# A change to a kernel

A Trainium2 kernel in Tile. Each change is traced through the code before it is run; then its result is given, and at the end why.

## The reference

~~~python
import jax
import jax.numpy as jnp
from jax import lax
import numpy as np
D_MODEL = 2048
BATCH = 1
SEQ = 512
DEPTH = 1
GRID_W = 64
N_MIXERS = 2
N_NA_LAYERS = (DEPTH + N_MIXERS - 1) // N_MIXERS
N_MLA_LAYERS = DEPTH // N_MIXERS
RMS_EPS = 1e-6
NA_HEADS = 16
NA_HEAD_DIM = 128
NA_WIDTH = NA_HEADS * NA_HEAD_DIM
NA_KH_MAX = 8
NA_KW = 16
MLA_HEADS = 16
Q_LORA_RANK = 512
KV_LORA_RANK = 512
QK_NOPE_DIM = 128
QK_ROPE_DIM = 64
QK_HEAD_DIM = QK_NOPE_DIM + QK_ROPE_DIM
V_HEAD_DIM = 128
MLA_WIDTH = MLA_HEADS * V_HEAD_DIM
MLA_IN_DIM = Q_LORA_RANK + KV_LORA_RANK + QK_ROPE_DIM + MLA_WIDTH
ROPE_THETA = 10000.0
Q_BLOCK = 128
kernel_name = "hybrid_na_mla_sandwich_encoder"
def rms_norm(x, g):
    xf = x.astype(jnp.float32)
    y = xf * lax.rsqrt(jnp.mean(xf * xf, axis=-1, keepdims=True) + RMS_EPS)
    return (y * g.astype(jnp.float32)).astype(x.dtype)
def rope_tables(length):
    inv_freq = 1.0 / (ROPE_THETA ** (jnp.arange(0, QK_ROPE_DIM, 2, dtype=jnp.float32) / QK_ROPE_DIM))
    ang = jnp.arange(length, dtype=jnp.float32)[:, None] * inv_freq[None, :]
    return jnp.cos(ang), jnp.sin(ang)
def apply_rope(x, cos, sin):
    xf = x.astype(jnp.float32)
    x1, x2 = xf[..., 0::2], xf[..., 1::2]
    c, s = cos[None, :, None, :], sin[None, :, None, :]
    out = jnp.stack([x1 * c - x2 * s, x1 * s + x2 * c], axis=-1)
    return out.reshape(x.shape).astype(x.dtype)
def neighbourhood_attention(q, k, v, rpb):
    B, L, H, Dh = q.shape
    rows = L // GRID_W
    kh = min(NA_KH_MAX, rows)
    kw = NA_KW
    qg = q.reshape(B, rows, GRID_W, H, Dh)
    kg = k.reshape(B, rows, GRID_W, H, Dh)
    vg = v.reshape(B, rows, GRID_W, H, Dh)
    col = jnp.arange(GRID_W)
    col_start = jnp.clip(col - kw // 2, 0, GRID_W - kw)
    col_idx = col_start[:, None] + jnp.arange(kw)[None, :]
    dc = col_idx - col[:, None] + (kw - 1)
    scale = Dh ** -0.5
    def one_row(r):
        row_start = jnp.clip(r - kh // 2, 0, rows - kh)
        k_rows = lax.dynamic_slice_in_dim(kg, row_start, kh, axis=1)
        v_rows = lax.dynamic_slice_in_dim(vg, row_start, kh, axis=1)
        k_nb = jnp.take(k_rows, col_idx, axis=2)
        v_nb = jnp.take(v_rows, col_idx, axis=2)
        q_r = lax.dynamic_index_in_dim(qg, r, axis=1, keepdims=False)
        s = jnp.einsum('bqhd,bxqyhd->bhqxy', q_r, k_nb).astype(jnp.float32) * scale
        dr = row_start + jnp.arange(kh) - r + (NA_KH_MAX - 1)
        bias = rpb[:, dr[None, :, None], dc[:, None, :]]
        s = s + bias[None].astype(jnp.float32)
        p = jax.nn.softmax(s.reshape(B, H, GRID_W, kh * kw), axis=-1)
        p = p.reshape(B, H, GRID_W, kh, kw).astype(v.dtype)
        return jnp.einsum('bhqxy,bxqyhd->bqhd', p, v_nb)
    out = lax.map(one_row, jnp.arange(rows))
    return jnp.transpose(out, (1, 0, 2, 3, 4)).reshape(B, L, H * Dh)
def dense_attention(q, k, v, scale):
    B, L, H, Dq = q.shape
    Dv = v.shape[-1]
    nb = L // Q_BLOCK
    qb = jnp.transpose(q.reshape(B, nb, Q_BLOCK, H, Dq), (1, 0, 2, 3, 4))
    def one_block(qi):
        s = jnp.einsum('bqhd,bkhd->bhqk', qi, k).astype(jnp.float32) * scale
        p = jax.nn.softmax(s, axis=-1).astype(v.dtype)
        return jnp.einsum('bhqk,bkhd->bqhd', p, v)
    o = lax.map(one_block, qb)
    return jnp.transpose(o, (1, 0, 2, 3, 4)).reshape(B, L, H * Dv)
def na_mixer(h, w_in, rpb):
    B, L, _ = h.shape
    q, k, v, z = jnp.split(h @ w_in, 4, axis=-1)
    shp = (B, L, NA_HEADS, NA_HEAD_DIM)
    o = neighbourhood_attention(q.reshape(shp), k.reshape(shp), v.reshape(shp), rpb)
    return o, z
def mla_mixer(h, w_in, q_norm, w_q_b, kv_norm, w_kv_b):
    B, L, _ = h.shape
    splits = [Q_LORA_RANK, Q_LORA_RANK + KV_LORA_RANK, Q_LORA_RANK + KV_LORA_RANK + QK_ROPE_DIM]
    c_q, c_kv, k_rope, z = jnp.split(h @ w_in, splits, axis=-1)
    q = (rms_norm(c_q, q_norm) @ w_q_b).reshape(B, L, MLA_HEADS, QK_HEAD_DIM)
    kv = (rms_norm(c_kv, kv_norm) @ w_kv_b).reshape(B, L, MLA_HEADS, QK_NOPE_DIM + V_HEAD_DIM)
    cos, sin = rope_tables(L)
    q = jnp.concatenate([q[..., :QK_NOPE_DIM], apply_rope(q[..., QK_NOPE_DIM:], cos, sin)], axis=-1)
    k_r = apply_rope(k_rope[:, :, None, :], cos, sin)
    k = jnp.concatenate([kv[..., :QK_NOPE_DIM],
                         jnp.broadcast_to(k_r, (B, L, MLA_HEADS, QK_ROPE_DIM))], axis=-1)
    v = kv[..., QK_NOPE_DIM:]
    o = dense_attention(q, k, v, QK_HEAD_DIM ** -0.5)
    return o, z
def setup_inputs(seed: int = 0) -> dict:
    key = jax.random.key(seed)
    ks = jax.random.split(key, 13)
    def w(k, shape, fan_in):
        return jax.random.normal(k, shape, jnp.float32) * fan_in ** -0.5
    def gain(k, shape):
        return 1.0 + 0.05 * jax.random.normal(k, shape, jnp.float32)
    return {
        "x": jax.random.normal(ks[0], (BATCH, SEQ, D_MODEL), jnp.float32),
        "norm_pre": gain(ks[1], (DEPTH, D_MODEL)),
        "norm_post": gain(ks[2], (DEPTH, D_MODEL)),
        "na_w_in": w(ks[3], (N_NA_LAYERS, D_MODEL, 4 * NA_WIDTH), D_MODEL),
        "na_rpb": 0.1 * jax.random.normal(ks[4], (N_NA_LAYERS, NA_HEADS, 2 * NA_KH_MAX - 1, 2 * NA_KW - 1), jnp.float32),
        "na_w_out": w(ks[5], (N_NA_LAYERS, NA_WIDTH, D_MODEL), NA_WIDTH),
        "mla_w_in": w(ks[6], (N_MLA_LAYERS, D_MODEL, MLA_IN_DIM), D_MODEL),
        "mla_q_norm": gain(ks[7], (N_MLA_LAYERS, Q_LORA_RANK)),
        "mla_w_q_b": w(ks[8], (N_MLA_LAYERS, Q_LORA_RANK, MLA_HEADS * QK_HEAD_DIM), Q_LORA_RANK),
        "mla_kv_norm": gain(ks[9], (N_MLA_LAYERS, KV_LORA_RANK)),
        "mla_w_kv_b": w(ks[10], (N_MLA_LAYERS, KV_LORA_RANK, MLA_HEADS * (QK_NOPE_DIM + V_HEAD_DIM)), KV_LORA_RANK),
        "mla_w_out": w(ks[11], (N_MLA_LAYERS, MLA_WIDTH, D_MODEL), MLA_WIDTH),
    }
def reference(x, norm_pre, norm_post, na_w_in, na_rpb, na_w_out, mla_w_in, mla_q_norm,
              mla_w_q_b, mla_kv_norm, mla_w_kv_b, mla_w_out):
    for i in range(DEPTH):
        h = rms_norm(x, norm_pre[i])
        j = i // N_MIXERS
        if i % N_MIXERS == 0:
            o, z = na_mixer(h, na_w_in[j], na_rpb[j])
            w_out = na_w_out[j]
        else:
            o, z = mla_mixer(h, mla_w_in[j], mla_q_norm[j], mla_w_q_b[j], mla_kv_norm[j], mla_w_kv_b[j])
            w_out = mla_w_out[j]
        y = (o * jax.nn.silu(z)) @ w_out
        x = x + rms_norm(y, norm_post[i])
    return x
_drawn_inputs = setup_inputs
def setup_inputs(seed=0):
    import zlib
    import numpy as np
    out = dict(_drawn_inputs(seed))
    spreads = {}
    factors = {}
    for name, (base, spread) in spreads.items():
        noise = np.random.default_rng([zlib.crc32(name.encode()), seed]).standard_normal(out[name].shape)
        drawn = base * np.exp(spread * noise) if base else spread * noise
        out[name] = jnp.asarray(drawn.astype(out[name].dtype))
    for name, factor in factors.items():
        out[name] = (out[name] * factor).astype(out[name].dtype)
    return out
~~~

## The kernel

This version passes the check below.

~~~python
from contextlib import ExitStack
import numpy as np
import concourse.bass as bass
import concourse.tile as tile
from concourse import mybir
from concourse._compat import with_exitstack
from concourse.masks import make_identity
F32 = mybir.dt.float32
F32R = mybir.dt.float32r
AF = mybir.ActivationFunctionType
ALU = mybir.AluOpType
P = 128
D = 2048
L = 512
GRID_W = 64
ROWS = L // GRID_W
HEADS = 16
HD = 128
KW = 16
KT = D // P
EPS = 1e-6
SCALE = HD ** -0.5
NEG = -1.0e30
CK = 2
TBL = 48
@with_exitstack
def na_block(ctx: ExitStack, tc: tile.TileContext, xT, x, gpre, gpost, w_in, w_out, rpb, mask, out):
    nc = tc.nc
    PSUM = bass.MemoryType.PSUM
    cp = ctx.enter_context(tc.tile_pool(name="cp", bufs=1))
    wp = ctx.enter_context(tc.tile_pool(name="wp", bufs=3))
    hp = ctx.enter_context(tc.tile_pool(name="hp", bufs=KT))
    ap = ctx.enter_context(tc.tile_pool(name="ap", bufs=2))
    sp = ctx.enter_context(tc.tile_pool(name="sp", bufs=2))
    pm = ctx.enter_context(tc.tile_pool(name="pm", bufs=1, space=PSUM))
    px = ctx.enter_context(tc.tile_pool(name="px", bufs=1, space=PSUM))
    def big(name, dt=F32):
        return ap.tile([P, L], dt, tag="big", name=name, bufs=15)
    gcol = cp.tile([P, KT], F32, name="gcol")
    nc.scalar.dma_start(gcol, gpre)
    ident = cp.tile([P, P], F32, name="ident")
    make_identity(nc, ident)
    ones = cp.tile([P, P], F32, name="ones")
    nc.gpsimd.memset(ones, 1.0)
    mhalf = cp.tile([P, 4], F32, name="mhalf")
    nc.gpsimd.memset(mhalf, -0.5)
    mask_sb = cp.tile([P, 3, 256], F32, name="mask_sb")
    nc.gpsimd.dma_start(mask_sb, mask)
    rstd_b = cp.tile([P, L], F32, name="rstd_b")
    edge = {}
    for par in range(2):
        edge[par, 0] = cp.tile([P, 256], F32, name=f"p0_{par}")
        nc.gpsimd.memset(edge[par, 0][:, 0:64], 0.0)
        edge[par, 3] = cp.tile([P, 256], F32, name=f"p3_{par}")
        nc.gpsimd.memset(edge[par, 3][:, 192:256], 0.0)
    def load_bias(h):
        raw = sp.tile([P, 7 * TBL + 32], F32, tag="braw", name=f"braw{h}")
        src = bass.AP(rpb.tensor, rpb.offset + h * 15 * TBL, [[1, 16], [TBL, 8], [1, 7 * TBL + 32]])
        nc.gpsimd.dma_start(raw, src)
        bm = sp.tile([P, 3, 256], F32, tag="bm", name=f"bm{h}")
        rev = bass.AP(raw.tensor, raw.offset + 7 * TBL + 31, [raw.ap[0], [-1, 32], [-TBL, 8]])
        for i in range(3):
            nc.vector.tensor_tensor(
                bm[:, i, :].rearrange("p (a b) -> p a b", b=8),
                rev,
                mask_sb[:, i, :].rearrange("p (a b) -> p a b", b=8),
                ALU.add,
            )
        return bm
    def load_w(src, n, name):
        raw = wp.tile([P, CK, L], F32, tag="raw", name=f"raw_{name}")
        nc.sync.dma_start(raw[:, :n, :], src)
        return raw
    def split_w(raw, n, name):
        hi = wp.tile([P, CK, L], F32R, tag="hi", name=f"hi_{name}")
        lo = wp.tile([P, CK, L], F32R, tag="lo", name=f"lo_{name}")
        nc.scalar.copy(hi[:, :n, :], raw[:, :n, :])
        nc.vector.tensor_tensor(lo[:, :n, :], raw[:, :n, :], hi[:, :n, :].bitcast(F32), ALU.subtract)
        return hi, lo
    def split(src, name, alloc=None):
        alloc = alloc or (lambda nm: big(nm, F32R))
        hi, lo = alloc(f"{name}h"), alloc(f"{name}l")
        nc.scalar.copy(hi, src)
        nc.vector.tensor_tensor(lo, src, hi.bitcast(F32), ALU.subtract)
        return hi, lo
    def mm3(o, a, b, start, stop):
        ah, al = a
        bh, bl = b
        nc.tensor.matmul(o, ah, bh, start=start, stop=False)
        nc.tensor.matmul(o, ah, bl, start=False, stop=False)
        nc.tensor.matmul(o, al, bh, start=False, stop=stop)
    hT = []
    acc = ap.tile([P, L], F32, tag="acc", name="acc", bufs=1)
    def take_x(raw, k0, n):
        for j in range(n):
            k = k0 + j
            hi = hp.tile([P, L], F32R, tag="hi", name=f"hth{k}")
            lo = hp.tile([P, L], F32R, tag="lo", name=f"htl{k}")
            nc.scalar.activation(hi, raw[:, j, :], AF.Copy, scale=gcol[:, k : k + 1])
            nc.vector.scalar_tensor_tensor(
                lo, raw[:, j, :], gcol[:, k : k + 1], hi.bitcast(F32), ALU.mult, ALU.subtract
            )
            hT.append((hi, lo))
    def square_x(raw, k0, n):
        for j in range(n):
            if k0 + j == 0:
                nc.scalar.activation(acc, raw[:, j, :], AF.Square)
            else:
                sq = big(f"sq{k0 + j}")
                nc.scalar.activation(sq, raw[:, j, :], AF.Square)
                nc.vector.tensor_tensor(acc, acc, sq, ALU.add)
    def finish_rstd():
        pc = px.tile([P, 4], F32, tag="T", name="pc")
        for t in range(4):
            nc.tensor.matmul(pc[:, t : t + 1], acc[:, t * P : (t + 1) * P], ones[:, 0:1], start=True, stop=True)
        ms = cp.tile([P, 4], F32, name="ms")
        nc.vector.tensor_scalar(ms, pc, 1.0 / D, EPS, ALU.mult, ALU.add)
        rc = cp.tile([P, 4], F32, name="rc")
        nc.gpsimd.tensor_tensor(rc, ms, mhalf, ALU.pow)
        dg = big("dg")
        for t in range(4):
            nc.vector.tensor_scalar(dg[:, t * P : (t + 1) * P], ident, rc[:, t : t + 1], None, ALU.mult)
        pb = px.tile([P, L], F32, tag="O", name="pb")
        nc.tensor.matmul(pb, ones, dg, start=True, stop=True)
        nc.scalar.copy(rstd_b, pb)
    g_raw = []
    def evac_q(ps, h):
        q = big(f"q{h}")
        nc.vector.scalar_tensor_tensor(q, ps, SCALE, rstd_b, ALU.mult, ALU.mult)
        return split(q, f"q{h}")
    def evac_k(ps, h):
        k = big(f"k{h}")
        nc.vector.tensor_tensor(k, ps, rstd_b, ALU.mult)
        return split(k, f"k{h}")
    def evac_v(ps, h):
        v = big(f"v{h}")
        nc.vector.tensor_tensor(v[:, 64:], ps[:, : L - 64], rstd_b[:, : L - 64], ALU.mult)
        nc.vector.tensor_tensor(v[:, :64], ps[:, L - 64 :], rstd_b[:, L - 64 :], ALU.mult)
        return v
    def evac_z(ps, h):
        z = big(f"z{h}")
        nc.vector.tensor_tensor(z, ps, rstd_b, ALU.mult)
        return z
    def gate(z, h):
        e = big(f"e{h}")
        nc.scalar.activation(e, z, AF.Exp, scale=-1.0)
        nc.vector.tensor_scalar(e, e, 1.0, None, ALU.add)
        nc.vector.reciprocal(e, e)
        nc.vector.tensor_tensor(z, z, e, ALU.mult)
    WIN = {0: (0, 64), 1: (64, 256), 2: (192, 0), 3: (256, 192)}
    VALID = {0: (64, 256), 1: (0, 256), 2: (0, 256), 3: (0, 192)}
    def scores(st):
        h = st["h"]
        qh, ql = st["q"]
        kh, kl = st["k"]
        st["s"] = {}
        for a, order in ((0, (0, 1)), (1, (3, 2))):
            s = px.tile([P, L], F32, tag="S", name=f"s{h}_{a}", bufs=2)
            for i in order:
                tok, col = WIN[i]
                mm3(
                    s[:, col : col + 256],
                    (qh[:, i * P : (i + 1) * P], ql[:, i * P : (i + 1) * P]),
                    (kh[:, tok : tok + 256], kl[:, tok : tok + 256]),
                    True,
                    True,
                )
            st["s"][a] = s
    def softmax(st):
        h, bm = st["h"], st["bm"]
        mx = sp.tile([P, 4], F32, tag="mx", name=f"mx{h}")
        sm = sp.tile([P, 4], F32, tag="sm", name=f"sm{h}")
        tt = {}
        for i in (0, 1, 3, 2):
            a = i // 2
            s = st["s"][a]
            lo, hi = VALID[i]
            base = 256 * (i % 2)
            t = sp.tile([P, 256], F32, tag="t", name=f"t{h}_{i}", bufs=4)
            nc.vector.tensor_tensor_reduce(
                out=t[:, lo:hi],
                in0=s[:, base + lo : base + hi],
                in1=bm[:, (0, 1, 1, 2)[i], lo:hi],
                op0=ALU.add,
                op1=ALU.max,
                scale=1.0,
                scalar=-3.0e38,
                accum_out=mx[:, i : i + 1],
            )
            tt[i] = t
        nm = sp.tile([P, 4], F32, tag="nm", name=f"nm{h}")
        nc.vector.tensor_scalar(nm, mx, -1.0, None, ALU.mult)
        st["p"] = {}
        for i in range(4):
            lo, hi = VALID[i]
            if i in (0, 3):
                p = edge[h % 2, i]
            else:
                p = sp.tile([P, 256], F32, tag=f"p{i}", name=f"p{h}_{i}")
            nc.scalar.activation(
                p[:, lo:hi], tt[i][:, lo:hi], AF.Exp, bias=nm[:, i : i + 1], accum_out=sm[:, i : i + 1]
            )
            st["p"][i] = p
        rs = sp.tile([P, 4], F32, tag="rs", name=f"rs{h}")
        nc.vector.reciprocal(rs, sm)
        for i in range(4):
            lo, hi = VALID[i]
            p = st["p"][i]
            nc.vector.tensor_scalar(p[:, lo:hi], p[:, lo:hi], rs[:, i : i + 1], None, ALU.mult)
    def v_tiles(st):
        h, v = st["h"], st["vT"]
        pt = px.tile([P, L], F32, tag="T", name=f"vt{h}")
        for j in range(4):
            nc.tensor.transpose(pt[:, j * P : (j + 1) * P], v[:, j * P : (j + 1) * P], ident)
        st["v"] = split(pt, f"vv{h}")
    def p_tiles(st, a):
        h, p = st["h"], st["p"]
        src = (((0, 0), (3, 1), (0, 1), (1, 0)), ((1, 1), (2, 0), (2, 1), (3, 0)))[a]
        pt = px.tile([P, L], F32, tag="T", name=f"pt{h}_{a}")
        for j, (i, half) in enumerate(src):
            nc.tensor.transpose(pt[:, j * P : (j + 1) * P], p[i][:, half * P : (half + 1) * P], ident)
        st["pt", a] = split(pt, f"pt{h}_{a}")
    def pv(st):
        h = st["h"]
        vh, vl = st["v"]
        o = px.tile([P, L], F32, tag="O", name=f"o{h}")
        first = True
        for j, a, half, dst in (
            (0, 0, 0, bass.AP(o.tensor, o.offset, [o.ap[0], [3 * P, 2], [1, P]])),
            (2, 1, 0, o[:, P : 3 * P]),
            (1, 0, 1, o[:, 0 : 2 * P]),
            (3, 1, 1, o[:, 2 * P : 4 * P]),
        ):
            ph, pl = st["pt", a]
            v = (vh[:, j * P : (j + 1) * P], vl[:, j * P : (j + 1) * P])
            m = slice(half * 256, half * 256 + 256)
            for n, (l, r) in enumerate(((v[0], ph), (v[0], pl), (v[1], ph))):
                rr = r[:, m]
                if j == 0:
                    rr = rr.rearrange("p (a b) -> p a b", b=P)
                nc.tensor.matmul(dst, l, rr, start=first, stop=(j == 3 and n == 2), skip_group_check=True)
                first = False
        g = ap.tile([P, L], F32, tag="g", name=f"g{h}", bufs=HEADS)
        nc.vector.tensor_tensor(g, o, st["z"], ALU.mult)
        g_raw.append(g)
    state = None
    hooks = {
        0: lambda st: (v_tiles(st), scores(st), softmax(st), gate(st["z"], st["h"])),
        3: lambda st: p_tiles(st, 0),
        4: lambda st: p_tiles(st, 1),
        6: pv,
    }
    for h in range(HEADS):
        if h == 0:
            plan = [1, 1] + [CK] * ((KT - 2) // CK)
        else:
            plan = [CK] * (KT // CK)
        banks = [pm.tile([P, L], F32, tag=f"u{u}", name=f"u{u}_{h}") for u in range(4)]
        st = {"h": h}
        k0 = 0
        xs = []
        for c, n in enumerate(plan):
            if h == 0:
                xr = wp.tile([P, CK, L], F32, tag="raw", name=f"xr{c}")
                nc.sync.dma_start(xr[:, :n, :], xT[k0 : k0 + n].rearrange("k p t -> p k t"))
                take_x(xr, k0, n)
            raw = load_w(w_in[h, k0 : k0 + n].rearrange("k p c -> p k c"), n, f"{h}_{c}")
            if c == 2:
                st["bm"] = load_bias(h)
            hi, lo = split_w(raw, n, f"{h}_{c}")
            if h == 0:
                square_x(xr, k0, n)
            for u in range(4):
                cs = slice(u * P, (u + 1) * P)
                for j in range(n):
                    k = k0 + j
                    mm3(banks[u], (hi[:, j, cs], lo[:, j, cs]), hT[k], k == 0, k == KT - 1)
            k0 += n
            if state is not None and c in hooks:
                hooks[c](state)
        if h == 0:
            finish_rstd()
        st["q"] = evac_q(banks[0], h)
        st["k"] = evac_k(banks[1], h)
        st["vT"] = evac_v(banks[2], h)
        st["z"] = evac_z(banks[3], h)
        state = st
    g_split = []
    def split_g(h):
        g_split.append(
            split(
                g_raw[h],
                f"g{h}",
                lambda nm: hp.tile([P, L], F32R, tag="hi" if nm.endswith("h") else "lo", name=f"s{nm}"),
            )
        )
    for h in range(HEADS - 1):
        split_g(h)
    ss = [cp.tile([P, 4], F32, name=f"ss{t}") for t in range(4)]
    yg = {}
    gp = []
    out_v = out.rearrange("(r c) d -> c r d", c=GRID_W)
    x_v = x.rearrange("(r c) d -> c r d", c=GRID_W)
    xres = {}
    for n in range(4):
        banks = [pm.tile([P, L], F32, tag=f"u{t}", name=f"y{t}_{n}") for t in range(4)]
        ns = slice(n * L, (n + 1) * L)
        gb = big(f"gpost{n}")
        nc.gpsimd.dma_start(gb, gpost[ns].partition_broadcast(P))
        for c in range(KT // CK):
            k0 = c * CK
            raw = load_w(w_out[k0 * P : (k0 + CK) * P, ns].rearrange("(k p) c -> p k c", p=P), CK, f"o{n}_{c}")
            hi, lo = split_w(raw, CK, f"o{n}_{c}")
            if n == 0 and c == 7:
                split_g(HEADS - 1)
            for t in range(4):
                ts = slice(t * P, (t + 1) * P)
                for j in range(CK):
                    k = k0 + j
                    gh, gl = g_split[k]
                    mm3(banks[t], (gh[:, ts], gl[:, ts]), (hi[:, j, :], lo[:, j, :]), k == 0, k == KT - 1)
            if n == 0 and c in hooks:
                hooks[c](state)
        for t in range(4):
            sq = big(f"ysq{n}_{t}")
            nc.scalar.activation(sq, banks[t], AF.Square, accum_out=ss[t][:, n : n + 1])
            y = ap.tile([P, L], F32, tag="g", name=f"yg{n}_{t}", bufs=HEADS)
            nc.vector.tensor_tensor(y, banks[t], gb, ALU.mult)
            yg[n, t] = y
    for t in range(4):
        tot = cp.tile([P, 1], F32, name=f"tot{t}")
        nc.vector.reduce_sum(tot, ss[t], axis=mybir.AxisListType.X)
        ms = cp.tile([P, 1], F32, name=f"yms{t}")
        nc.vector.tensor_scalar(ms, tot, 1.0 / D, EPS, ALU.mult, ALU.add)
        rc = cp.tile([P, 1], F32, name=f"yrc{t}")
        nc.gpsimd.tensor_tensor(rc, ms, mhalf[:, 0:1], ALU.pow)
        for n in range(4):
            ns = slice(n * L, (n + 1) * L)
            xr = big(f"xres{t}_{n}")
            nc.sync.dma_start(xr, x_v[16 * t : 16 * t + 16, :, ns])
            nc.vector.scalar_tensor_tensor(xr, yg[n, t], rc, xr, ALU.mult, ALU.add)
            nc.sync.dma_start(out_v[16 * t : 16 * t + 16, :, ns], xr)
def _mask():
    m = np.full((P, 3, GRID_W // 2, ROWS), NEG, np.float32)
    for typ, i in ((0, 0), (1, 1), (2, 3)):
        for c in range(16):
            col = 16 * i + c
            lo = min(max(col - KW // 2, 0), GRID_W - KW)
            for kc in range(32):
                key = 16 * i - 8 + kc
                if lo <= key < lo + KW and 0 <= key < GRID_W:
                    m[c * ROWS : (c + 1) * ROWS, typ, kc, :] = 0.0
    return np.ascontiguousarray(m.reshape(P, 3, 256))
def kernel(x, norm_pre, norm_post, na_w_in, na_rpb, na_w_out, **unused):
    import concourse.bacc as bacc
    from concourse.bass_utils import run_bass_kernel_spmd
    x2 = np.asarray(x).reshape(L, D)
    xT = x2.reshape(ROWS, GRID_W, KT, P).transpose(2, 3, 1, 0).reshape(KT, P, L)
    gpre = np.asarray(norm_pre)[0].reshape(KT, P).T
    w_in = np.asarray(na_w_in)[0].reshape(KT, P, 4, HEADS, HD).transpose(3, 0, 1, 2, 4).reshape(HEADS, KT, P, 4 * HD)
    rpb = np.pad(np.asarray(na_rpb)[0][:, ::-1, ::-1], ((0, 0), (0, 0), (8, TBL - 39)))
    feeds = {
        "xT": xT,
        "x": x2,
        "gpre": gpre,
        "gpost": np.asarray(norm_post)[0],
        "w_in": w_in,
        "w_out": np.asarray(na_w_out)[0],
        "rpb": rpb,
        "mask": _mask(),
    }
    feeds = {k: np.ascontiguousarray(v) for k, v in feeds.items()}
    nc = bacc.Bacc("TRN2", target_bir_lowering=False, num_devices=1)
    aps = {k: nc.dram_tensor(f"in_{k}", v.shape, mybir.dt.from_np(v.dtype), kind="ExternalInput").ap() for k, v in feeds.items()}
    out = nc.dram_tensor("out", (L, D), F32, kind="ExternalOutput").ap()
    with tile.TileContext(nc) as tc:
        na_block(tc, *(aps[k] for k in ("xT", "x", "gpre", "gpost", "w_in", "w_out", "rpb", "mask")), out)
    r = run_bass_kernel_spmd(nc, [{f"in_{k}": v for k, v in feeds.items()}], core_ids=[0])
    return r.results[0]["out"].reshape(1, L, D)
~~~

## The check

Each version is built for the chip and then run in the instruction-level simulator with its race detector on. The run must end, and the outputs must be finite and agree with the reference within bounds. A version can fail by a data race, a semaphore race, a deadlock, NaN or inf, wrong values, a read of memory that it has not written, or a refusal by the build. The simulator fills memory that was never written with NaN and refuses most reads of bytes that still belong to an earlier tile. Tile gives a tile its slot at its first write; tiles of one tag take their slots in the order in which the code first writes them, while other ready work may be reordered; a deadlock over slots is found when the kernel is built.

## Change 1, to the kernel above

~~~diff
--- before.py
+++ after.py
@@ -23,6 +23,15 @@
 NEG = -1.0e30
 CK = 2
 TBL = 48
+NBIG = 26
+WARM = 12
+SHIFT = P // 2
+STEPS = (
+    (("q", 0), ("k", 0), ("z", 0), ("q", 1)),
+    None,
+    (("k", 1), ("z", 1), ("q", 2), ("k", 2)),
+    (("z", 2), ("q", 3), ("k", 3), ("z", 3)),
+)
 @with_exitstack
 def na_block(ctx: ExitStack, tc: tile.TileContext, xT, x, gpre, gpost, w_in, w_out, rpb, mask, out):
     nc = tc.nc
@@ -35,26 +44,17 @@
     pm = ctx.enter_context(tc.tile_pool(name="pm", bufs=1, space=PSUM))
     px = ctx.enter_context(tc.tile_pool(name="px", bufs=1, space=PSUM))
     def big(name, dt=F32):
-        return ap.tile([P, L], dt, tag="big", name=name, bufs=15)
+        return ap.tile([P, L], dt, tag="big", name=name, bufs=NBIG)
+    nc.scalar.preload_act_table_set("exp_and_others")
+    ones = cp.tile([P, P], F32, name="ones")
+    nc.vector.memset(ones, 1.0)
     gcol = cp.tile([P, KT], F32, name="gcol")
-    nc.scalar.dma_start(gcol, gpre)
-    ident = cp.tile([P, P], F32, name="ident")
-    make_identity(nc, ident)
-    ones = cp.tile([P, P], F32, name="ones")
-    nc.gpsimd.memset(ones, 1.0)
-    mhalf = cp.tile([P, 4], F32, name="mhalf")
-    nc.gpsimd.memset(mhalf, -0.5)
-    mask_sb = cp.tile([P, 3, 256], F32, name="mask_sb")
-    nc.gpsimd.dma_start(mask_sb, mask)
-    rstd_b = cp.tile([P, L], F32, name="rstd_b")
-    edge = {}
-    for par in range(2):
-        edge[par, 0] = cp.tile([P, 256], F32, name=f"p0_{par}")
-        nc.gpsimd.memset(edge[par, 0][:, 0:64], 0.0)
-        edge[par, 3] = cp.tile([P, 256], F32, name=f"p3_{par}")
-        nc.gpsimd.memset(edge[par, 3][:, 192:256], 0.0)
+    nc.gpsimd.dma_start(gcol, gpre)
+    warm = px.tile([P, P], F32, tag="T", name="warm")
+    for i in range(WARM):
+        nc.tensor.matmul(warm, ones, ones, start=True, stop=True)
     def load_bias(h):
-        raw = sp.tile([P, 7 * TBL + 32], F32, tag="braw", name=f"braw{h}")
+        raw = sp.tile([P, 7 * TBL + 32], F32, tag="braw", name=f"braw{h}", bufs=1)
         src = bass.AP(rpb.tensor, rpb.offset + h * 15 * TBL, [[1, 16], [TBL, 8], [1, 7 * TBL + 32]])
         nc.gpsimd.dma_start(raw, src)
         bm = sp.tile([P, 3, 256], F32, tag="bm", name=f"bm{h}")
@@ -89,59 +89,62 @@
         nc.tensor.matmul(o, ah, bh, start=start, stop=False)
         nc.tensor.matmul(o, ah, bl, start=False, stop=False)
         nc.tensor.matmul(o, al, bh, start=False, stop=stop)
-    hT = []
-    acc = ap.tile([P, L], F32, tag="acc", name="acc", bufs=1)
-    def take_x(raw, k0, n):
-        for j in range(n):
-            k = k0 + j
-            hi = hp.tile([P, L], F32R, tag="hi", name=f"hth{k}")
-            lo = hp.tile([P, L], F32R, tag="lo", name=f"htl{k}")
-            nc.scalar.activation(hi, raw[:, j, :], AF.Copy, scale=gcol[:, k : k + 1])
-            nc.vector.scalar_tensor_tensor(
-                lo, raw[:, j, :], gcol[:, k : k + 1], hi.bitcast(F32), ALU.mult, ALU.subtract
-            )
-            hT.append((hi, lo))
-    def square_x(raw, k0, n):
-        for j in range(n):
-            if k0 + j == 0:
-                nc.scalar.activation(acc, raw[:, j, :], AF.Square)
-            else:
-                sq = big(f"sq{k0 + j}")
-                nc.scalar.activation(sq, raw[:, j, :], AF.Square)
-                nc.vector.tensor_tensor(acc, acc, sq, ALU.add)
-    def finish_rstd():
+    xr, hT = {}, {}
+    def load_x(k, eng):
+        xr[k] = big(f"xr{k}")
+        eng.dma_start(xr[k], xT[k])
+    def take_x(k):
+        hi = hp.tile([P, L], F32R, tag="hi", name=f"hth{k}")
+        lo = hp.tile([P, L], F32R, tag="lo", name=f"htl{k}")
+        nc.scalar.activation(hi, xr[k], AF.Copy, scale=gcol[:, k : k + 1])
+        nc.vector.scalar_tensor_tensor(
+            lo, xr[k], gcol[:, k : k + 1], hi.bitcast(F32), ALU.mult, ALU.subtract
+        )
+        hT[k] = (hi, lo)
+    def square_x(k):
+        nc.scalar.activation(xr[k], xr[k], AF.Square)
+        if k:
+            nc.vector.tensor_tensor(xr[0], xr[0], xr[k], ALU.add)
+    rstd_b = cp.tile([P, L], F32, name="rstd_b")
+    rc = cp.tile([P, 4], F32, name="rc")
+    def rstd_columns():
+        acc = xr[0]
         pc = px.tile([P, 4], F32, tag="T", name="pc")
         for t in range(4):
             nc.tensor.matmul(pc[:, t : t + 1], acc[:, t * P : (t + 1) * P], ones[:, 0:1], start=True, stop=True)
         ms = cp.tile([P, 4], F32, name="ms")
         nc.vector.tensor_scalar(ms, pc, 1.0 / D, EPS, ALU.mult, ALU.add)
-        rc = cp.tile([P, 4], F32, name="rc")
         nc.gpsimd.tensor_tensor(rc, ms, mhalf, ALU.pow)
+    def rstd_rows():
         dg = big("dg")
         for t in range(4):
             nc.vector.tensor_scalar(dg[:, t * P : (t + 1) * P], ident, rc[:, t : t + 1], None, ALU.mult)
         pb = px.tile([P, L], F32, tag="O", name="pb")
         nc.tensor.matmul(pb, ones, dg, start=True, stop=True)
         nc.scalar.copy(rstd_b, pb)
-    g_raw = []
-    def evac_q(ps, h):
-        q = big(f"q{h}")
-        nc.vector.scalar_tensor_tensor(q, ps, SCALE, rstd_b, ALU.mult, ALU.mult)
-        return split(q, f"q{h}")
-    def evac_k(ps, h):
-        k = big(f"k{h}")
-        nc.vector.tensor_tensor(k, ps, rstd_b, ALU.mult)
-        return split(k, f"k{h}")
-    def evac_v(ps, h):
-        v = big(f"v{h}")
-        nc.vector.tensor_tensor(v[:, 64:], ps[:, : L - 64], rstd_b[:, : L - 64], ALU.mult)
-        nc.vector.tensor_tensor(v[:, :64], ps[:, L - 64 :], rstd_b[:, L - 64 :], ALU.mult)
-        return v
-    def evac_z(ps, h):
-        z = big(f"z{h}")
-        nc.vector.tensor_tensor(z, ps, rstd_b, ALU.mult)
-        return z
-    def gate(z, h):
+    q_of, k_of, z_of, bm_of, s_of, p_of, pt_of, g_of = ({} for _ in range(8))
+    v_of = {}
+    def evac(kind, ps, h):
+        t = big(f"{kind}{h}")
+        for dst, src in ((slice(0, L - SHIFT), slice(SHIFT, L)), (slice(L - SHIFT, L), slice(0, SHIFT))):
+            if kind == "q":
+                nc.vector.scalar_tensor_tensor(t[:, dst], ps[:, src], SCALE, rstd_b[:, src], ALU.mult, ALU.mult)
+            else:
+                nc.vector.tensor_tensor(t[:, dst], ps[:, src], rstd_b[:, src], ALU.mult)
+        if kind == "q":
+            q_of[h] = split(t, f"q{h}")
+        elif kind == "k":
+            k_of[h] = split(t, f"k{h}")
+        else:
+            z_of[h] = t
+    def evac_v(ps, j, grp):
+        hi, lo = big(f"v{grp}_{j}h", F32R), big(f"v{grp}_{j}l", F32R)
+        s = rc[:, j : j + 1]
+        nc.scalar.activation(hi, ps, AF.Copy, scale=s)
+        nc.vector.scalar_tensor_tensor(lo, ps, s, hi.bitcast(F32), ALU.mult, ALU.subtract)
+        v_of[grp, j] = (hi, lo)
+    def gate(h):
+        z = z_of[h]
         e = big(f"e{h}")
         nc.scalar.activation(e, z, AF.Exp, scale=-1.0)
         nc.vector.tensor_scalar(e, e, 1.0, None, ALU.add)
@@ -149,11 +152,9 @@
         nc.vector.tensor_tensor(z, z, e, ALU.mult)
     WIN = {0: (0, 64), 1: (64, 256), 2: (192, 0), 3: (256, 192)}
     VALID = {0: (64, 256), 1: (0, 256), 2: (0, 256), 3: (0, 192)}
-    def scores(st):
-        h = st["h"]
-        qh, ql = st["q"]
-        kh, kl = st["k"]
-        st["s"] = {}
+    def scores(h):
+        qh, ql = q_of[h]
+        kh, kl = k_of[h]
         for a, order in ((0, (0, 1)), (1, (3, 2))):
             s = px.tile([P, L], F32, tag="S", name=f"s{h}_{a}", bufs=2)
             for i in order:
@@ -165,21 +166,23 @@
                     True,
                     True,
                 )
-            st["s"][a] = s
-    def softmax(st):
-        h, bm = st["h"], st["bm"]
+            s_of[h, a] = s
+    def softmax(h):
+        bm = bm_of[h]
         mx = sp.tile([P, 4], F32, tag="mx", name=f"mx{h}")
         sm = sp.tile([P, 4], F32, tag="sm", name=f"sm{h}")
-        tt = {}
+        nm = sp.tile([P, 4], F32, tag="nm", name=f"nm{h}")
+        rs = sp.tile([P, 4], F32, tag="rs", name=f"rs{h}")
         for i in (0, 1, 3, 2):
-            a = i // 2
-            s = st["s"][a]
             lo, hi = VALID[i]
             base = 256 * (i % 2)
-            t = sp.tile([P, 256], F32, tag="t", name=f"t{h}_{i}", bufs=4)
+            if i in (0, 3):
+                p = edge[i]
+            else:
+                p = sp.tile([P, 256], F32, tag=f"p{i}", name=f"p{h}_{i}")
             nc.vector.tensor_tensor_reduce(
-                out=t[:, lo:hi],
-                in0=s[:, base + lo : base + hi],
+                out=p[:, lo:hi],
+                in0=s_of[h, i // 2][:, base + lo : base + hi],
                 in1=bm[:, (0, 1, 1, 2)[i], lo:hi],
                 op0=ALU.add,
                 op1=ALU.max,
@@ -187,42 +190,27 @@
                 scalar=-3.0e38,
                 accum_out=mx[:, i : i + 1],
             )
-            tt[i] = t
-        nm = sp.tile([P, 4], F32, tag="nm", name=f"nm{h}")
+            p_of[h, i] = p
         nc.vector.tensor_scalar(nm, mx, -1.0, None, ALU.mult)
-        st["p"] = {}
-        for i in range(4):
+        for i in (0, 1, 3, 2):
             lo, hi = VALID[i]
-            if i in (0, 3):
-                p = edge[h % 2, i]
-            else:
-                p = sp.tile([P, 256], F32, tag=f"p{i}", name=f"p{h}_{i}")
+            p = p_of[h, i]
             nc.scalar.activation(
-                p[:, lo:hi], tt[i][:, lo:hi], AF.Exp, bias=nm[:, i : i + 1], accum_out=sm[:, i : i + 1]
+                p[:, lo:hi], p[:, lo:hi], AF.Exp, bias=nm[:, i : i + 1], accum_out=sm[:, i : i + 1]
             )
-            st["p"][i] = p
-        rs = sp.tile([P, 4], F32, tag="rs", name=f"rs{h}")
         nc.vector.reciprocal(rs, sm)
-        for i in range(4):
+        for i in (0, 1, 3, 2):
             lo, hi = VALID[i]
-            p = st["p"][i]
+            p = p_of[h, i]
             nc.vector.tensor_scalar(p[:, lo:hi], p[:, lo:hi], rs[:, i : i + 1], None, ALU.mult)
-    def v_tiles(st):
-        h, v = st["h"], st["vT"]
-        pt = px.tile([P, L], F32, tag="T", name=f"vt{h}")
-        for j in range(4):
-            nc.tensor.transpose(pt[:, j * P : (j + 1) * P], v[:, j * P : (j + 1) * P], ident)
-        st["v"] = split(pt, f"vv{h}")
-    def p_tiles(st, a):
-        h, p = st["h"], st["p"]
+    def p_tiles(h, a):
         src = (((0, 0), (3, 1), (0, 1), (1, 0)), ((1, 1), (2, 0), (2, 1), (3, 0)))[a]
         pt = px.tile([P, L], F32, tag="T", name=f"pt{h}_{a}")
         for j, (i, half) in enumerate(src):
-            nc.tensor.transpose(pt[:, j * P : (j + 1) * P], p[i][:, half * P : (half + 1) * P], ident)
-        st["pt", a] = split(pt, f"pt{h}_{a}")
-    def pv(st):
-        h = st["h"]
-        vh, vl = st["v"]
+            p = p_of[h, i]
+            nc.tensor.transpose(pt[:, j * P : (j + 1) * P], p[:, half * P : (half + 1) * P], ident)
+        pt_of[h, a] = split(pt, f"pt{h}_{a}")
+    def pv(h):
         o = px.tile([P, L], F32, tag="O", name=f"o{h}")
         first = True
         for j, a, half, dst in (
@@ -231,115 +219,163 @@
             (1, 0, 1, o[:, 0 : 2 * P]),
             (3, 1, 1, o[:, 2 * P : 4 * P]),
         ):
-            ph, pl = st["pt", a]
-            v = (vh[:, j * P : (j + 1) * P], vl[:, j * P : (j + 1) * P])
+            ph, pl = pt_of[h, a]
+            vh, vl = (t[:, (h % 4) * P : (h % 4 + 1) * P] for t in v_of[h // 4, j])
             m = slice(half * 256, half * 256 + 256)
-            for n, (l, r) in enumerate(((v[0], ph), (v[0], pl), (v[1], ph))):
+            for n, (l, r) in enumerate(((vh, ph), (vh, pl), (vl, ph))):
                 rr = r[:, m]
                 if j == 0:
                     rr = rr.rearrange("p (a b) -> p a b", b=P)
                 nc.tensor.matmul(dst, l, rr, start=first, stop=(j == 3 and n == 2), skip_group_check=True)
                 first = False
         g = ap.tile([P, L], F32, tag="g", name=f"g{h}", bufs=HEADS)
-        nc.vector.tensor_tensor(g, o, st["z"], ALU.mult)
-        g_raw.append(g)
-    state = None
-    hooks = {
-        0: lambda st: (v_tiles(st), scores(st), softmax(st), gate(st["z"], st["h"])),
-        3: lambda st: p_tiles(st, 0),
-        4: lambda st: p_tiles(st, 1),
-        6: pv,
-    }
-    for h in range(HEADS):
-        if h == 0:
-            plan = [1, 1] + [CK] * ((KT - 2) // CK)
-        else:
-            plan = [CK] * (KT // CK)
-        banks = [pm.tile([P, L], F32, tag=f"u{u}", name=f"u{u}_{h}") for u in range(4)]
-        st = {"h": h}
+        nc.vector.tensor_tensor(g, o, z_of[h], ALU.mult)
+        g_of[h] = g
+    def attend(h, at):
+        return {
+            at[0]: lambda: (scores(h), softmax(h), gate(h)),
+            at[1]: lambda: p_tiles(h, 0),
+            at[2]: lambda: p_tiles(h, 1),
+            at[3]: lambda: pv(h),
+        }
+    load_x(0, nc.scalar)
+    ident = cp.tile([P, P], F32, name="ident")
+    make_identity(nc, ident)
+    mhalf = cp.tile([P, 4], F32, name="mhalf")
+    nc.gpsimd.memset(mhalf, -0.5)
+    mask_sb = cp.tile([P, 3, 256], F32, name="mask_sb")
+    nc.gpsimd.dma_start(mask_sb, mask)
+    edge = {}
+    for i, zero in ((0, slice(0, 64)), (3, slice(192, 256))):
+        edge[i] = cp.tile([P, 256], F32, name=f"edge{i}")
+        nc.gpsimd.memset(edge[i][:, zero], 0.0)
+    ahead = 1
+    for step in range(16):
+        grp = step // 4
+        units = STEPS[step % 4]
+        h0 = 4 * grp
+        beside = (h0 - 2, h0 - 1, h0, h0 + 1)[step % 4]
+        hooks = attend(beside, (0, 2, 3, 4)) if beside >= 0 else {}
+        plan = [1, 1] + [CK] * ((KT - 2) // CK) if step == 0 else [CK] * (KT // CK)
+        banks = [pm.tile([P, L], F32, tag=f"u{u}", name=f"u{u}_{step}") for u in range(4)]
         k0 = 0
-        xs = []
         for c, n in enumerate(plan):
-            if h == 0:
-                xr = wp.tile([P, CK, L], F32, tag="raw", name=f"xr{c}")
-                nc.sync.dma_start(xr[:, :n, :], xT[k0 : k0 + n].rearrange("k p t -> p k t"))
-                take_x(xr, k0, n)
-            raw = load_w(w_in[h, k0 : k0 + n].rearrange("k p c -> p k c"), n, f"{h}_{c}")
+            raw = load_w(w_in[step, k0 : k0 + n].rearrange("k p c -> p k c"), n, f"{step}_{c}")
+            if step == 0:
+                while ahead < min(KT, 2 * (k0 + n)):
+                    load_x(ahead, nc.sync)
+                    ahead += 1
+                for k in range(k0, k0 + n):
+                    take_x(k)
+            hi, lo = split_w(raw, n, f"{step}_{c}")
+            if step == 0:
+                for k in range(k0, k0 + n):
+                    square_x(k)
             if c == 2:
-                st["bm"] = load_bias(h)
-            hi, lo = split_w(raw, n, f"{h}_{c}")
-            if h == 0:
-                square_x(xr, k0, n)
+                bm_of[h0 + step % 4] = load_bias(h0 + step % 4)
+            if step == 0 and c == 0:
+                for a, b in ((hi, 0), (hi, 1), (lo, 0)):
+                    for u in range(4):
+                        nc.tensor.matmul(
+                            banks[u], a[:, 0, u * P : (u + 1) * P], hT[0][b], start=a is hi and b == 0, stop=False
+                        )
+                k0 += n
+                continue
             for u in range(4):
                 cs = slice(u * P, (u + 1) * P)
                 for j in range(n):
                     k = k0 + j
-                    mm3(banks[u], (hi[:, j, cs], lo[:, j, cs]), hT[k], k == 0, k == KT - 1)
+                    if units is None:
+                        w = (hi[:, j, :], lo[:, j, :])
+                        mm3(banks[u], tuple(t[:, cs] for t in hT[k]), w, k == 0, k == KT - 1)
+                    else:
+                        mm3(banks[u], (hi[:, j, cs], lo[:, j, cs]), hT[k], k == 0, k == KT - 1)
+                if step == 0 and c == len(plan) - 1:
+                    if u == 0:
+                        rstd_columns()
+                    if u == 2:
+                        rstd_rows()
             k0 += n
-            if state is not None and c in hooks:
-                hooks[c](state)
-        if h == 0:
-            finish_rstd()
-        st["q"] = evac_q(banks[0], h)
-        st["k"] = evac_k(banks[1], h)
-        st["vT"] = evac_v(banks[2], h)
-        st["z"] = evac_z(banks[3], h)
-        state = st
-    g_split = []
+            if c in hooks:
+                hooks[c]()
+        for u in range(4):
+            if units is None:
+                evac_v(banks[u], u, grp)
+            else:
+                evac(units[u][0], banks[u], h0 + units[u][1])
+    g_split = {}
     def split_g(h):
-        g_split.append(
-            split(
-                g_raw[h],
-                f"g{h}",
-                lambda nm: hp.tile([P, L], F32R, tag="hi" if nm.endswith("h") else "lo", name=f"s{nm}"),
-            )
-        )
-    for h in range(HEADS - 1):
+        def alloc(nm):
+            return hp.tile([P, L], F32R, tag="hi" if nm.endswith("h") else "lo", name=f"s{nm}")
+        g_split[h] = split(g_of[h], f"g{h}", alloc)
+    for h in range(HEADS - 2):
         split_g(h)
-    ss = [cp.tile([P, 4], F32, name=f"ss{t}") for t in range(4)]
-    yg = {}
-    gp = []
+    part = cp.tile([P, 4, 4], F32, name="part")
+    ms3 = cp.tile([P, 4], F32, name="ms3")
+    msy = cp.tile([P, 4], F32, name="msy")
+    rcy = cp.tile([P, 4], F32, name="rcy")
     out_v = out.rearrange("(r c) d -> c r d", c=GRID_W)
     x_v = x.rearrange("(r c) d -> c r d", c=GRID_W)
-    xres = {}
+    yg, xres = {}, {}
+    hooks = {**attend(HEADS - 2, (0, 1, 2, 3))}
+    more = attend(HEADS - 1, (1, 3, 4, 5))
+    NCH = KT // CK
     for n in range(4):
         banks = [pm.tile([P, L], F32, tag=f"u{t}", name=f"y{t}_{n}") for t in range(4)]
         ns = slice(n * L, (n + 1) * L)
         gb = big(f"gpost{n}")
         nc.gpsimd.dma_start(gb, gpost[ns].partition_broadcast(P))
-        for c in range(KT // CK):
-            k0 = c * CK
-            raw = load_w(w_out[k0 * P : (k0 + CK) * P, ns].rearrange("(k p) c -> p k c", p=P), CK, f"o{n}_{c}")
-            hi, lo = split_w(raw, CK, f"o{n}_{c}")
-            if n == 0 and c == 7:
-                split_g(HEADS - 1)
-            for t in range(4):
-                ts = slice(t * P, (t + 1) * P)
-                for j in range(CK):
-                    k = k0 + j
-                    gh, gl = g_split[k]
-                    mm3(banks[t], (gh[:, ts], gl[:, ts]), (hi[:, j, :], lo[:, j, :]), k == 0, k == KT - 1)
-            if n == 0 and c in hooks:
-                hooks[c](state)
-        for t in range(4):
+        ws = {}
+        def mm_out(t, c):
+            ts = slice(t * P, (t + 1) * P)
+            hi, lo = ws[c]
+            for j in range(CK):
+                k = c * CK + j
+                gh, gl = g_split[k]
+                mm3(banks[t], (gh[:, ts], gl[:, ts]), (hi[:, j, :], lo[:, j, :]), k == 0, k == KT - 1)
+        def finish_sum(t):
             sq = big(f"ysq{n}_{t}")
-            nc.scalar.activation(sq, banks[t], AF.Square, accum_out=ss[t][:, n : n + 1])
+            nc.scalar.activation(sq, banks[t], AF.Square, accum_out=part[:, t, n : n + 1])
             y = ap.tile([P, L], F32, tag="g", name=f"yg{n}_{t}", bufs=HEADS)
             nc.vector.tensor_tensor(y, banks[t], gb, ALU.mult)
             yg[n, t] = y
-    for t in range(4):
-        tot = cp.tile([P, 1], F32, name=f"tot{t}")
-        nc.vector.reduce_sum(tot, ss[t], axis=mybir.AxisListType.X)
-        ms = cp.tile([P, 1], F32, name=f"yms{t}")
-        nc.vector.tensor_scalar(ms, tot, 1.0 / D, EPS, ALU.mult, ALU.add)
-        rc = cp.tile([P, 1], F32, name=f"yrc{t}")
-        nc.gpsimd.tensor_tensor(rc, ms, mhalf[:, 0:1], ALU.pow)
-        for n in range(4):
-            ns = slice(n * L, (n + 1) * L)
-            xr = big(f"xres{t}_{n}")
-            nc.sync.dma_start(xr, x_v[16 * t : 16 * t + 16, :, ns])
-            nc.vector.scalar_tensor_tensor(xr, yg[n, t], rc, xr, ALU.mult, ALU.add)
-            nc.sync.dma_start(out_v[16 * t : 16 * t + 16, :, ns], xr)
+        tail = 3 if n == 3 else 0
+        for c in range(NCH):
+            src = w_out[c * CK * P : (c + 1) * CK * P, ns].rearrange("(k p) c -> p k c", p=P)
+            ws[c] = split_w(load_w(src, CK, f"o{n}_{c}"), CK, f"o{n}_{c}")
+            if c < NCH - tail:
+                for t in range(4):
+                    mm_out(t, c)
+            if n == 0:
+                if c in hooks:
+                    hooks[c]()
+                if c in more:
+                    more[c]()
+                if c == 3:
+                    split_g(HEADS - 2)
+                if c == 5:
+                    split_g(HEADS - 1)
+            if n == 2 and c % 2 == 1:
+                t = c // 2
+                for m in range(4):
+                    xres[t, m] = big(f"xres{t}_{m}")
+                    nc.sync.dma_start(xres[t, m], x_v[16 * t : 16 * t + 16, :, m * L : (m + 1) * L])
+        for t in range(4):
+            for c in range(NCH - tail, NCH):
+                mm_out(t, c)
+            finish_sum(t)
+            col = slice(t, t + 1)
+            if n == 2:
+                nc.vector.reduce_sum(ms3[:, col], part[:, t, 0:3], axis=mybir.AxisListType.X)
+                nc.vector.tensor_scalar(ms3[:, col], ms3[:, col], 1.0 / D, EPS, ALU.mult, ALU.add)
+            if n == 3:
+                nc.vector.tensor_scalar(msy[:, col], part[:, t, 3:4], 1.0 / D, ms3[:, col], ALU.mult, ALU.add)
+                nc.gpsimd.tensor_tensor(rcy[:, col], msy[:, col], mhalf[:, 0:1], ALU.pow)
+                for m in range(4):
+                    r = xres[t, m]
+                    nc.vector.scalar_tensor_tensor(r, yg[m, t], rcy[:, col], r, ALU.mult, ALU.add)
+                    eng = nc.scalar if t == 3 and m % 2 else nc.sync
+                    eng.dma_start(out_v[16 * t : 16 * t + 16, :, m * L : (m + 1) * L], r)
 def _mask():
     m = np.full((P, 3, GRID_W // 2, ROWS), NEG, np.float32)
     for typ, i in ((0, 0), (1, 1), (2, 3)):
@@ -356,8 +392,14 @@
     from concourse.bass_utils import run_bass_kernel_spmd
     x2 = np.asarray(x).reshape(L, D)
     xT = x2.reshape(ROWS, GRID_W, KT, P).transpose(2, 3, 1, 0).reshape(KT, P, L)
+    xT = np.roll(xT, SHIFT, axis=2)
     gpre = np.asarray(norm_pre)[0].reshape(KT, P).T
-    w_in = np.asarray(na_w_in)[0].reshape(KT, P, 4, HEADS, HD).transpose(3, 0, 1, 2, 4).reshape(HEADS, KT, P, 4 * HD)
+    w5 = np.asarray(na_w_in)[0].reshape(KT, P, 4, HEADS, HD)
+    w_in = []
+    for step in range(16):
+        units = STEPS[step % 4] or [("v", j) for j in range(4)]
+        w_in.append(np.concatenate([w5[:, :, "qkvz".index(a), 4 * (step // 4) + j] for a, j in units], axis=-1))
+    w_in = np.stack(w_in)
     rpb = np.pad(np.asarray(na_rpb)[0][:, ::-1, ::-1], ((0, 0), (0, 0), (8, TBL - 39)))
     feeds = {
         "xT": xT,
~~~

### Trace

1. The hunks in order.
   - Constants `NBIG = 26`, `WARM`, `SHIFT = 64` and `STEPS` (units per projection step).
   - Tag `big` goes from 15 to 26 slots. An ACT table preload is added, `ones` moves to the vector engine, `gcol` to a gpsimd DMA, and warm-up matmuls go into px tag `T`. `braw` gets `bufs=1`.
   - x tiles move to tag `big`, squared in place and summed into `xr[0]`. Tag `acc` is dropped, and rstd is split into columns and rows.
   - The evacs unroll a 64-token shift. `evac_v` writes token-major v for four heads.
   - Softmax drops tag `t`, works in place, and uses one `edge[i]` instead of `edge[h % 2, i]`.
   - `v_tiles` is removed. `p_tiles` and `pv` take `h` and read dictionaries. `attend(h, at)` places four stages on chunks.
   - The main loop has 16 steps of four units, with head `step - 2` beside.
   - The output loop runs heads 14 and 15 inside n = 0, prefetches `xres` in n = 2 and finishes per t in n = 3.
   - The host rolls xT by 64 and repacks `w_in`.

2. SBUF space, in bytes per partition.
   - wp: 3 tags x 3 x 4096 = 36864. hp: 2 x 16 x 2048 = 65536. ap: 26 x 2048 + 16 x 2048 = 86016.
   - cp: ones 512, ident 512, mask 3072, rstd_b 2048, edges 2048, and eight small tiles of about 320 = 8512.
   - sp: braw 1472, bm 6144, p1 and p2 4096, and small tiles of about 256 = 11968.
   - The sum is 208896. The Trainium skill (SBUF) gives about 208 KiB usable, so about 3,900 remain. It fits.
   - PSUM: pm has u0..u3, and px has T, O and S x 2. That is 8 banks, closed.

3. Does tag `big` run out?
   - Step 0 holds 16 xr tiles, then `dg`; the x tiles are free after the squares and the column matmuls.
   - End of step%4 = 1: q0, k0 (4), z0, q1 (2), v (8) = 15.
   - End of step%4 = 2: q1 and v remain (10), plus k1, z1, q2, k2 (7) = 17.
   - End of step%4 = 3: q2, k2 and v (12), plus z2, q3, k3, z3 (6) = 18.
   - End of the next step%4 = 0: 13 left plus 7 = 20. `e` makes 21, and evac temporaries add only a few.
   - v of the old group dies in `pv(h0-1)` at c = 4 of step%4 = 1, before the new `evac_v`.
   - Output loop: 18 plus gb plus `e` at first; later 16 xres, gb tiles and ysq. All stay under 26, with every release tied to earlier code. Closed.

4. Does the shift agree with the removed v shift? The old code wrote `v[:, 64:]` from `ps[:, : L - 64]`. `np.roll(xT, SHIFT, axis=2)` gives the same order, so v token tile j comes straight from `hT[k]` columns. q, k and z copy `slice(SHIFT, L)` to `slice(0, L - SHIFT)`, undoing the roll, with `rstd_b[:, src]` in rolled order too. `rc` column j scales rolled tokens on partitions. The values match.

5. Step 0 details. The first chunk issues start only for `a is hi and b == 0`, once per bank. Later chunks pass `k == 0` false, so they accumulate, and k = 15 closes the group. `rstd_columns` reads `xr[0]` after all squares in code order, and `ident` and `mhalf` are written before the loop. `evac_v` reads PSUM on ACT and DVE, with one PSUM tensor input and `rc` in SBUF, which is legal. `split_w` writes only `:n` and only that is read. Closed.

6. Small rings. bm(s) is loaded at c = 2 of step s, after `softmax(s-2)` at c = 0, so two slots suffice. braw is read by the three adds before its next load. In n = 3, `tail = 3` keeps the hi/lo pairs of chunks 5, 6 and 7, exactly three slots, and chunk 4 is consumed before chunk 7 needs its slot. g: `yg` reuses slots after every split. `split_g(14)` follows `pv(14)` at c = 3, `split_g(15)` follows `pv(15)` at c = 5, and both are first read at c = 7. Closed.

7. The single `edge[i]`: can a softmax overwrite it before the previous head's transposes have read it? In the main loop stages sit at (0, 2, 3, 4) with one head per step: softmax at c = 0, both `p_tiles` at c = 2 and 3. Head h+1 starts in the next step. That part is safe.

8. The output loop is different: `hooks = {**attend(HEADS - 2, (0, 1, 2, 3))}` and `more = attend(HEADS - 1, (1, 3, 4, 5))`. By hand for n = 0:
   - c = 0: scores, softmax and gate of 14; `edge[0]` and `edge[3]` hold head 14.
   - c = 1: `p_tiles(14, 0)` reads (0,0), (3,1), (0,1), (1,0). Then `more[1]` runs `softmax(15)`, where `if i in (0, 3): p = edge[i]` rewrites `edge[0][:, 64:256]` and `edge[3][:, 0:192]`.
   - c = 2: `p_tiles(14, 1)` reads (1,1), (2,0), (2,1), (3,0). The last is `p_of[14, 3][:, 0:128]`, and `p_of[14, 3]` is the same tile `edge[3]`.
   Program order now puts head 15's write before head 14's read.

9. Can Tile rescue it? Tile keeps the order of code for conflicting accesses to one tile: the transpose at c = 2 depends on the latest writer, the normalise of `softmax(15)`. No rotation exists, since `edge[3]` is one cp tile. The removed `edge[h % 2, i]` kept heads 14 and 15 apart. p1 and p2 are in tag rings of two slots, so (1,1) and (2,*) are still head 14's. The accesses are ordered and the bytes written, so neither a race nor an unwritten read arises.

10. Size of the error. For head 14, query tile 3 (128 of 512 tokens), the first 128 of the 192 valid window keys carry head 15's probabilities. `pv(14)` multiplies them with head 14's v. The contribution of one head of 16 is then largely wrong for a quarter of the tokens, roughly a tenth or more of y there. Post-norm does not remove it. The values stay finite, as both halves are normalised probabilities.

11. The remaining places: `xres` has all 16 tiles made in n = 2 at c = 1, 3, 5, 7 before n = 3. `ms3` is complete at n = 2, and `msy` adds the fourth part scaled by 1/D, matching the mean plus EPS. `preload_act_table_set` is a builder call whose body is left out; it moves no data of the kernel's tiles. No other fault closes.

12. Weighing: space, slot rings, shift and accumulation hold. The overwritten `edge[3]` between c = 1 and c = 2 of n = 0 is certain on every schedule, because program order itself is wrong. The forecast is finite but wrong output for the 128 tokens of query tile 3, through head 14.

Verdict before the run: it gives wrong values (chance of passing: 4 in 100).

### Result

The version gave wrong values.

~~~text
output 0 (1, 512, 2048): relative error 7.843e-02 (under 2e-2 is asked for); farthest at (0, 306, 787): -0.11684155464172363 for 1.422245979309082
~~~

## Trying a fix

Step 8 found it. The farthest element, (0, 306, 787), is token 306, grid column 50, thus query tile 3; the relative error is 7.843e-02. A repair must put softmax(15) after p_tiles(14, 1); moving its stage keeps the single edge tiles.

~~~diff
--- before.py
+++ after.py
@@ -319,5 +319,5 @@
     yg, xres = {}, {}
     hooks = {**attend(HEADS - 2, (0, 1, 2, 3))}
-    more = attend(HEADS - 1, (1, 3, 4, 5))
+    more = attend(HEADS - 1, (2, 3, 4, 5))
     NCH = KT // CK
     for n in range(4):
~~~

At c = 2 the code runs hooks[c] before more[c], so the transposes of head 14 read edge[3] before softmax(15) rewrites it. At c = 3, pv(14) precedes p_tiles(15, 0), and pv(15) stays at c = 5, before split_g(15). No tile is added and no space changes; tag big stays below 26. The remaining risk is a smaller value fault hidden by this one, since the bound is 2e-2. Chance of passing: 93 in 100.

The patched version passed the check.

The pass confirms that moving one stage of head 15 is enough: the values come within the bound and the build accepts the new order. The patched version was not run on a chip. The patch cures the fault and keeps the single `edge[i]`. It gives up having `softmax(15)` a chunk earlier, so only one chunk step now separates it from `p_tiles(15, 0)`. The sentence before the patch that a repair must put `softmax(15)` after `p_tiles(14, 1)` is too strict: it holds only while the two heads share `edge[3]`. Separate copies by parity, `edge[h % 2, i]`, would also keep heads 14 and 15 apart, and their 2048 more bytes per partition would fit in the about 3,900 that step 2 leaves. No other printed place needs mending.

## Why change 1 failed

The deciding rule comes from the code: bytes of a shared tile must be read by the old head for the last time before the next head overwrites them, because Tile keeps the program order of conflicting accesses to one tile and so preserves a wrong order too. Before the change one head's stages ran at a time, and the parity copies kept neighbouring heads apart as well. A chip would be harmed too, since the program itself computes the wrong product.

The trace in hindsight. The real cause was reached. Step 8 decided it, by running n = 0 through c = 1 and c = 2; step 9 rightly excluded a race, and step 10 placed the damage in the right query tile. One statement is loose, in step 10: "both halves are normalised probabilities". Each part is a slice of a row normalised over 192 columns, so the mixed row need not sum to one; it is still finite. Step 11's remark on `preload_act_table_set` rested on a left-out body; the patched version keeps that call and passes. The pass also settles the space and slot doubts for the build. The runs showed no second fault.

To carry over. When a change merges per-parity copies of a tile into one, walk every place where two heads' stages interleave, the tail with its own schedule included, and check that the old head's last read of any bytes comes before the next head's first write to them.
